# A change to a kernel

A Trainium2 kernel in raw Bass. Each change is traced through the code before it is run; then its result is given, and at the end why.

## The inputs

From the reference program:

~~~python
D_MODEL = 1024
BATCH = 1
SEQ = 512
DEPTH = 1
HEAD_DIM = 64
FOX_HEADS = 8
FOX_W = FOX_HEADS * HEAD_DIM
CONV_WIDTH = 512
CONV_K = 3
NSA_HEADS = 8
NSA_KV_GROUPS = 2
NSA_W = NSA_HEADS * HEAD_DIM
NSA_KV_W = NSA_KV_GROUPS * HEAD_DIM
CMP_LEN = 32
CMP_STRIDE = 16
SEL_LEN = 64
SEL_TOP = 16
WIN = 512
Q_BLOCK = 128
D_FF = 2816
FFN_CONV_K = 3
N_BRANCH = 3
EPS = 1e-6
NEG_INF = -1e30
FORCE_BONUS = 1e4
IN_SIZES = (D_MODEL, D_MODEL, D_MODEL,
            FOX_W, FOX_W, FOX_W, FOX_HEADS,
            CONV_WIDTH, CONV_WIDTH, CONV_WIDTH,
            NSA_W,
            NSA_KV_W, NSA_KV_W,
            NSA_KV_W, NSA_KV_W,
            NSA_KV_W, NSA_KV_W,
            NSA_HEADS * 3)
IN_DIM = sum(IN_SIZES)
FOX_F_OFFSET = 3 * D_MODEL + 3 * FOX_W
kernel_name = 'hybrid_fox_shortconv_nsa_block'
~~~

The reference program's inputs, by name, type and shape:

~~~text
x: float32 [1, 512, 1024]
norm_mix_g: float32 [1, 1024]
w_in: float32 [1, 1024, 7456]
b_in: float32 [1, 7456]
cmp_pe_k: float32 [1, 32, 64]
cmp_w1_k: float32 [1, 2048, 64]
cmp_w2_k: float32 [1, 64, 64]
cmp_pe_v: float32 [1, 32, 64]
cmp_w1_v: float32 [1, 2048, 64]
cmp_w2_v: float32 [1, 64, 64]
sc_conv_w: float32 [1, 3, 512]
w_br_a: float32 [1, 512, 1024]
w_br_b: float32 [1, 512, 1024]
w_br_c: float32 [1, 512, 1024]
w_o: float32 [1, 1024, 1024]
norm_ffn_g: float32 [1, 1024]
w_up: float32 [1, 1024, 5632]
ffn_conv_w: float32 [1, 3, 2816]
w_down: float32 [1, 2816, 1024]
norm_final_g: float32 [1024]
~~~

## The kernel

This version passes the check below. Parts that the changes do not touch are left out, as marked.

~~~python
import concourse.bass as bass
from concourse import mybir
from contextlib import ExitStack
D_MODEL = 1024
SEQ = 512
HEAD_DIM = 64
FOX_HEADS = 8
NSA_HEADS = 8
BR_W = 512
D_FF = 2816
CMP_LEN = 32
CMP_STRIDE = 16
EPS = 1e-6
NEG = -8e30
SCALE = HEAD_DIM ** -0.5
P128 = 128
KT = D_MODEL // P128
QT = SEQ // P128
FT = D_FF // P128
PAIRS = FOX_HEADS // 2
CH = KT * P128
O_GA, O_GB, O_GC = 0, D_MODEL, 2 * D_MODEL
O_FQ = 3 * D_MODEL
O_FK = O_FQ + BR_W
O_FV = O_FK + BR_W
O_FF = O_FV + BR_W
O_CB = O_FF + FOX_HEADS
O_CC = O_CB + BR_W
O_CX = O_CC + BR_W
O_NQ = O_CX + BR_W
O_KC = O_NQ + BR_W
O_VC, O_KS, O_VS, O_KW, O_VW = (O_KC + P128 * n for n in range(1, 6))
O_NG = O_VW + P128
C_GATE = 0
C_FQ, C_FK = 24, 28
C_CB, C_CC, C_CX = 32, 36, 40
C_NQ = 44
C_NK = 48
C_SC = 52
C_GMIX, C_GFFN = 64, 72
C_PEK = 80
N_COLS1 = C_PEK + CMP_LEN
C_FFN = 0
C_PEV = 3 * FT
N_COLS2 = C_PEV + CMP_LEN
N_FOX, T_FOX = 7, 7
N_CMP, T_CMP = N_FOX + 6 * PAIRS, T_FOX + 6 * PAIRS
N_NSA, T_NSA = N_CMP + 2, T_CMP + 2
N_MIX, T_MIX = N_NSA + 8 * PAIRS, T_NSA + 10 * PAIRS
N_WO, T_WO = N_MIX + 6, T_MIX + 10
N_UP, T_UP = N_WO + 8, T_WO + 8
N_DN, T_DN = N_UP + 2 * FT, T_UP + 2 * FT
N_END = N_DN + FT
NSA_TILES = (0, 1, 2, 3, 5, 6, 7, 9)
Z_FOX = (1, 1)
Z_CMP = tuple(z + 3 * PAIRS for z in Z_FOX)
Z_NSA = tuple(z + 1 for z in Z_CMP)
Z_MIX = tuple(z + 5 * PAIRS for z in Z_NSA)
Z_WO = tuple(z + 5 for z in Z_MIX)
Z_UP = tuple(z + 4 for z in Z_WO)
MIX_ORDER = (("gc", 6), ("yc", 0), ("yc", 2), ("gc", 7), ("yc", 4), ("yc", 6))
Y_DVE, Y_POOL = (0, 1, 2, 3, 6, 7), (4, 5)
Y_STORES = [(0, 1, 0), (0, 2, 1), (1, 1, 4), (0, 3, 2), (0, 4, 3), (1, 2, 5), (0, 5, 6), (0, 6, 7)]
N_BLK = SEQ // CMP_STRIDE
CZ_W = 2 * N_BLK + 2
P_LEN = [P128 * (i + 1) for i in range(QT)]
P_OFF = [0, 128, 384, 768]
P_ALL = sum(P_LEN)
T_LEN = [SEQ - P128 * j for j in range(QT)]
T_OFF = [0, 512, 1024, 896]
def hybrid_block(nc, x, norm_mix_g, w_in, b_in, cmp_pe_k, cmp_w1_k, cmp_w2_k, cmp_pe_v, cmp_w1_v,
                 cmp_w2_v, sc_conv_w, w_br_a, w_br_b, w_br_c, w_o, norm_ffn_g, w_up, ffn_conv_w,
                 w_down, norm_final_g, out):
    F = mybir.dt.float32
    R = mybir.dt.float32r
    ACT = mybir.ActivationFunctionType
    ALU = mybir.AluOpType
    AX = mybir.AxisListType
    ds = bass.ds
    w_in, b_in = w_in[0], b_in[0]
    w_o, w_up, w_down = w_o[0], w_up[0], w_down[0]
    w_br = [w_br_a[0], w_br_b[0], w_br_c[0]]
    with ExitStack() as ctx:
        def sb(name, shape, dt=F, scope=ctx):
            return scope.enter_context(nc.sbuf_tensor(name, shape, dt))
        def sem(name):
            return ctx.enter_context(nc.semaphore(name))
        raw = sb("raw", [P128, 2, CH])
        w_hi = sb("w_hi", [P128, 2, CH], R)
        w_lo = sb("w_lo", [P128, 2, CH], R)
        with ExitStack() as s:
            y_out = sb("y_out", [P128, 2 * QT, BR_W], F, s)
            y_raw = sb("y_raw", [P128, 2 * QT, BR_W], F, s)
        h_hi = sb("h_hi", [P128, KT, SEQ], R)
        h_lo = sb("h_lo", [P128, KT, SEQ], R)
        ident = sb("ident", [P128, P128])
        ones = sb("ones", [P128, P128])
        cols1 = sb("cols1", [P128, N_COLS1])
        cols2 = sb("cols2", [P128, N_COLS2])
        half_b = sb("half_b", [P128, 24])
        stat = sb("stat", [P128, 4, 4])
        eps_c = sb("eps_c", [P128, 1])
        act_cell = sb("act_cell", [P128, 5])
        wait_cell = sb("wait_cell", [P128, 5])
        with ExitStack() as s:
            x_in = sb("x_in", [P128, QT, D_MODEL], F, s)
            x_n = sb("x_n", [P128, QT, D_MODEL], F, s)
        with ExitStack() as s:
            v_f = sb("v_f", [P128, QT, BR_W], F, s)
            v2_f = sb("v2_f", [P128, QT, 2, P128], F, s)
        br_hi = sb("br_hi", [P128, 2 * PAIRS, SEQ], R)
        br_lo = sb("br_lo", [P128, 2 * PAIRS, SEQ], R)
        att = ExitStack()
        q_hi = sb("q_hi", [P128, SEQ], R, att)
        q_lo = sb("q_lo", [P128, SEQ], R, att)
        nk_hi = sb("nk_hi", [P128, 4, SEQ], R, att)
        nk_lo = sb("nk_lo", [P128, 4, SEQ], R, att)
        vn_hi = sb("vn_hi", [P128, 2, 2, QT, P128], R, att)
        vn_lo = sb("vn_lo", [P128, 2, 2, QT, P128], R, att)
# ... lines 120 to 152 left out
        with ExitStack() as s:
            fv_hi = sb("fv_hi", [P128, QT, BR_W], R, s)
            fv_lo = sb("fv_lo", [P128, QT, BR_W], R, s)
            vp_hi = sb("vp_hi", [P128, 2, QT, P128], R, s)
            vp_lo = sb("vp_lo", [P128, 2, QT, P128], R, s)
# ... lines 158 to 167 left out
            ng_t = sb("ng_t", [P128, QT, 32], F, s)
            vb = sb("vb", [P128, BR_W + 2 * P128], F, s)
            w1 = sb("w1", [P128, 2, CMP_STRIDE, 2, HEAD_DIM], F, s)
            w2k = sb("w2k", [HEAD_DIM, 2, P128], F, s)
# ... lines 172 to 193 left out
        v_t = sb("v_t", [P128, SEQ], F, ffn)
        g_out = sb("g_out", [P128, D_MODEL], F, ffn)
        ffn.close()
        S = [ctx.enter_context(nc.psum_tensor(f"s_bank{n}", [P128, SEQ], F)) for n in range(5)]
        O = ctx.enter_context(nc.psum_tensor("o_bank", [P128, SEQ], F))
        Z = [ctx.enter_context(nc.psum_tensor(f"z_bank{n}", [P128, SEQ], F)) for n in range(2)]
        banks = [*S, O, *Z]
        cum_dram = nc.dram_tensor("cum_scratch", [FOX_HEADS, SEQ], F, kind="Internal").ap()
        raw_loaded = [sem("raw_loaded0"), sem("raw_loaded1")]
# ... lines 203 to 234 left out
        exp_done = sem("exp_done")
        inv_ready = sem("inv_ready")
        normed = sem("normed")
        pt_ready = sem("pt_ready")
        pt_hi_done = sem("pt_hi_done")
        pt_lo_done = sem("pt_lo_done")
        pv_s_done = sem("pv_s_done")
        pv_done = sem("pv_done")
        o_hi_done = sem("o_hi_done"); o_lo_done = sem("o_lo_done")
        cz_ready = sem("cz_ready"); hid_done = sem("hid_done"); hid_ready = sem("hid_ready"); sel_ready = sem("sel_ready"); hid_sum = sem("hid_sum")
        gelu_done = sem("gelu_done")
        cmp_done = sem("cmp_done"); cmp_hi = sem("cmp_hi"); cmp_lo = sem("cmp_lo")
        c_scored = sem("c_scored"); c_step = sem("c_step"); c_exp = sem("c_exp")
        c_ready = sem("c_ready"); c_t = sem("c_t"); c_t_hi = sem("c_t_hi"); c_t_lo = sem("c_t_lo")
        alibi_ready = sem("alibi_ready"); alibi_scaled = sem("alibi_scaled")
        mixed_a = sem("mixed_a"); mix_done = sem("mix_done"); gb_used = sem("gb_used")
        yc_free = sem("yc_free")
        mix_hi = sem("mix_hi"); mix_lo = sem("mix_lo"); gc_done = sem("gc_done")
        xr_loaded = sem("xr_loaded"); xr_t = sem("xr_t"); xr_copied = sem("xr_copied");
        xg_hi = sem("xg_hi"); xg_lo = sem("xg_lo"); sq_done = sem("sq_done"); acc_done = sem("acc_done")
        ss_done = sem("ss_done"); rs_sqrt = sem("rs_sqrt"); rs_ready = sem("rs_ready")
        u_ready = sem("u_ready"); u_w2 = sem("u_w2"); u_step = sem("u_step"); u_silu = sem("u_silu")
        v_ready = sem("v_ready"); uv_done = sem("uv_done"); act_hi_done = sem("act_hi_done"); act_lo_done = sem("act_lo_done")
        down_done = sem("down_done"); x3_done = sem("x3_done"); x3_t = sem("x3_t")
        y_sqd = sem("y_sqd"); y_ms = sem("y_ms"); y_sqrt = sem("y_sqrt"); y_rs = sem("y_rs")
        g_loaded = sem("g_loaded")
        y_scaled = sem("y_scaled"); y_dve = sem("y_dve"); y_pool = sem("y_pool"); y_stored = sem("y_stored")
        neg_pre = sem("neg_pre")
        c_red = sem("c_red")
        eps_ready = sem("eps_ready")
        N_CONST = 23
        K_ORDER = (0, 2, 3, 4, 5, 6, 7, 1)
        x_bank = [banks[(k + 6) % KT] for k in range(KT)]
        def pt_part(tile, b):
            if b < 4:
                return tile[:, b // 2, SEQ * (b % 2):SEQ * (b % 2) + SEQ], S[b][:, :]
            return tile[:, :, 2 * SEQ:P_ALL], S[4][:, :].rearrange("p (a q) -> p a q", a=2)
        block = ctx.enter_context(nc.Block())
        w_k = w_in.rearrange("(k p) n -> p k n", p=P128)
        up_k = w_up.rearrange("(k p) n -> p k n", p=P128)
        wo_k = w_o.rearrange("(k p) n -> p k n", p=P128)
        @block.sync
        def _(sp):
            def view(slot, k):
                return raw[:, slot, :].rearrange("p (k m) -> p k m", k=k)
            def raw_free(n):
                if not isinstance(n, int) or n >= 2:
                    sp.wait_ge(lo_split, n - 1)
            def load8(n, slot, src, col):
                raw_free(n)
                for h in range(2):
                    sp.dma_start(view(slot, KT)[:, 4 * h:4 * h + 4, :],
                                 src[:, 4 * h:4 * h + 4, ds(col, P128)]).then_inc(raw_loaded[slot], 16)
            def load_nq(n, slot, t):
                raw_free(n)
                for g in range(2):
                    sp.dma_start(view(slot, KT)[:, :, 64 * g:64 * g + 64],
                                 w_k[:, :, ds(O_NQ + 256 * g + HEAD_DIM * t, HEAD_DIM)]).then_inc(raw_loaded[slot], 16)
            def load_ab(n, slot, m):
                raw_free(n)
                for b in range(2):
                    sp.dma_start(view(slot, KT)[:, 4 * b:4 * b + 4, :],
                                 w_br[b].rearrange("(k p) n -> p k n", p=P128)[:, :, ds(P128 * m, P128)]) \
                        .then_inc(raw_loaded[slot], 16)
# ... lines 299 to 318 left out
            def load_v(n):
                raw_free(n)
                for kk in range(2):
                    sp.dma_start(view(n % 2, 2)[:, kk, :], w_k[:, 2 * (n - 1) + kk, O_FV:O_FF]).then_inc(raw_loaded[n % 2], 16)
# ... lines 323 to 345 left out
            for n in range(5, N_FOX):
                raw_free(n)
                for b, o in enumerate((O_VS, O_VW)):
                    sp.dma_start(view(n % 2, 4)[:, :, P128 * b:P128 * b + P128],
                                 w_k[:, 4 * (n - 5):4 * (n - 5) + 4, o:o + P128]).then_inc(raw_loaded[n % 2], 16)
# ... lines 351 to 376 left out
            def load_yc(n, m):
                raw_free(n)
                for g in range(2):
                    sp.dma_start(view(n % 2, 4)[64 * g:64 * g + 64, :, :],
                                 w_br[2].rearrange("(g t d) n -> g d t n", g=2, d=HEAD_DIM)[g, :, :, P128 * m:P128 * (m + 2)]) \
                        .then_inc(raw_loaded[n % 2], 16)
            n = N_MIX
            for step in MIX_ORDER:
                if step[0] == "yc":
                    load_yc(n, step[1])
                else:
                    load8(n, n % 2, w_k, O_GC + P128 * step[1])
                n += 1
                if step == ("yc", 2):
                    sp.wait_ge(pv_done, 2 * PAIRS + 1)
                    for t in range(QT):
                        sp.dma_start(x_r[:, t, :], x_v[:, t, :]).then_inc(xr_loaded, 16)
            for m in range(KT):
                load8(n, n % 2, wo_k, P128 * m)
                n += 1
            with sp.Fori(0, FT) as i:
                load8(N_UP + 2 * i, 1, up_k, P128 * i)
                load8(N_UP + 2 * i + 1, 0, up_k, D_FF + P128 * i)
            def load_down(n, slot, j):
                raw_free(n)
                for h in range(2):
                    sp.dma_start(view(slot, 2)[:, h, :], w_down[ds(P128 * j, P128), BR_W * h:BR_W * h + BR_W]) \
                        .then_inc(raw_loaded[slot], 16)
            with sp.Fori(0, FT // 2) as i:
                load_down(N_DN + 2 * i, 1, 2 * i)
                load_down(N_DN + 2 * i + 1, 0, 2 * i + 1)
            sp.dma_start(g_out[:, :], norm_final_g.rearrange("(a n) -> a n", a=1).to_broadcast([P128, D_MODEL])).then_inc(g_loaded, 16)
            out_v = out[0].rearrange("(t p) n -> p t n", p=P128)
            for done, count, n in Y_STORES:
                sp.wait_ge((y_dve, y_pool)[done], count)
                t, h = n % QT, n // QT
                sp.dma_start(out_v[:, t, BR_W * h:BR_W * h + BR_W], y_out[:, n, :]).then_inc(y_stored, 16)
            sp.wait_ge(y_stored, 16 * 2 * QT)
        @block.gpsimd
        def _(pool):
            def split_lo(slot, n):
                pool.wait_ge(hi_split, n + 1)
                pool.tensor_tensor(w_lo[:, slot, :], raw[:, slot, :], w_hi[:, slot, :].bitcast(F), ALU.subtract) \
                    .then_inc(lo_split, 1)
            pool.memset(rows1[:, HEAD_DIM:P128], 0.0).then_inc(rows_zero, 1)
            pool.memset(rows2[:, HEAD_DIM:P128], 0.0).then_inc(rows_zero, 1)
            pool.memset(raw[:, 0, :], 0.0).then_inc(raw0_zero, 1)
            pool.memset(ident[:, :], 0.0).then_inc(consts, 1)
            pool.memset(ones[:, :], 1.0).then_inc(consts, 1)
            pool.wait_ge(consts, 1)
            pool.affine_select(out=ident[:, :], in_=ident[:, :], compare_op=ALU.not_equal, fill=1.0,
                               base=0, pattern=[[-1, P128]], channel_multiplier=1).then_inc(consts, 1)
            pool.memset(tri[:, :], 0.0).then_inc(consts, 1)
            pool.memset(f_one[:, :], 1.0).then_inc(consts, 1)
            pool.memset(c_mask[:, :, :, :], 1.0).then_inc(consts, 1)
            pool.iota(c_bias[:, :, :, :], [[-P128, QT], [0, 2], [CMP_STRIDE, CMP_LEN]], base=CMP_LEN - 1,
                      channel_multiplier=-1, allow_small_or_imprecise_dtypes=True).then_inc(consts, 1)
            pool.wait_ge(consts, 7)
            pool.affine_select(out=tri[:, :], in_=tri[:, :], compare_op=ALU.is_ge, fill=NEG,
                               base=0, pattern=[[-1, P128]], channel_multiplier=1).then_inc(consts, 1)
            pool.affine_select(out=c_mask[:, :, :, :], in_=c_mask[:, :, :, :], compare_op=ALU.is_ge, fill=0.0,
                               base=1 - CMP_LEN, pattern=[[P128, QT], [0, 2], [-CMP_STRIDE, CMP_LEN]],
                               channel_multiplier=1).then_inc(consts, 1)
            for a in range(2):
                pool.tensor_scalar(c_bias[:, :, a, :], c_bias[:, :, a, :], 0.5 ** (1 + 4 * a), None, ALU.mult).then_inc(consts, 1)
            pool.wait_ge(consts, 11)
            pool.affine_select(out=c_bias[:, :, :, :], in_=c_bias[:, :, :, :], compare_op=ALU.is_ge, fill=4 * NEG,
# ... lines 444 to 462 left out
            with pool.Fori(0, PAIRS) as i:
                n = N_FOX + 6 * i
                split_lo(0, n + 1)
                pool.wait_ge(pv_done, i + 1)
                for hl, (dst, src) in enumerate(((vp_hi, fv_hi), (vp_lo, fv_lo))):
                    for a in range(2):
                        pool.tensor_copy(dst[:, a, :, 64 * a:64 * a + 64],
                                         src[:, :, ds(P128 * i + 64 * a, 64)].bitcast(F)).then_inc(vpad, 1)
                split_lo(1, n + 2)
                pool.wait_ge(masked, i + 1)
                pool.wait_ge(fbias_loaded, 16 * i + 16)
                for a in range(2):
                    pool.tensor_tensor(f_diag[:, a, :, :], f_bias[:, a, :].rearrange("p (t m) -> p t m", m=P128),
                                       tri[:, :].rearrange("p (o m) -> p o m", o=1).to_broadcast([P128, QT, P128]), ALU.add) \
                        .then_inc(diag_ready, 1)
                split_lo(0, n + 3)
                split_lo(1, n + 4)
                split_lo(0, n + 5)
                split_lo(1, n + 6)
            assert N_NSA % 2 == 1 and N_END % 2 == 1
            for n in range(N_CMP + 1, N_NSA + 2):
                split_lo(n % 2, n)
            pool.wait_ge(masked, PAIRS + 1)
            pool.wait_ge(pv_done, PAIRS + 1)
            pool.wait_ge(conv_lo, PAIRS + 1)
            pool.wait_ge(cmp_done, 2)
            for a in range(2):
                pool.iota(alibi[:, a, :], [[1, SEQ]], base=P128 - SEQ, channel_multiplier=-1,
                          allow_small_or_imprecise_dtypes=True).then_inc(alibi_ready, 1)
            pool.wait_ge(alibi_ready, 2)
            pool.affine_select(out=alibi[:, :, :], in_=alibi[:, :, :], compare_op=ALU.is_ge, fill=64 * NEG,
                               base=SEQ - P128, pattern=[[0, 2], [-1, SEQ]], channel_multiplier=1).then_inc(alibi_ready, 1)
            with pool.Fori(0, (N_END - N_NSA - 2) // 2) as i:
                split_lo(1, N_NSA + 2 * i + 2)
                split_lo(0, N_NSA + 2 * i + 3)
            pool.wait_ge(g_loaded, 16)
            for c, n in enumerate(Y_POOL):
                pool.wait_ge(y_scaled, c + 1)
                h = n // QT
                pool.tensor_tensor(y_out[:, n, :], y_raw[:, n, :], g_out[:, BR_W * h:BR_W * h + BR_W], ALU.mult)                     .then_inc(y_pool, 1)
        @block.tensor
        def _(pe):
            def mm3(out, w, r, first, last):
                pe.matmul(out, w[0], r[0], start=first, stop=False)
                pe.matmul(out, w[0], r[1], start=False, stop=False)
                return pe.matmul(out, w[1], r[0], start=False, stop=last)
            def wt(slot, k, k_tiles=KT, m=0):
                wide = CH // k_tiles
                o = k * wide + m
                return w_hi[:, slot, o:o + P128], w_lo[:, slot, o:o + P128]
            def project(slot, z, n, z_count, act=(h_hi, h_lo), ready=None):
                pe.wait_ge(z_free[z], z_count)
                pe.wait_ge(lo_split, n + 1)
                for k in range(KT):
                    if ready:
                        pe.wait_ge(ready, k + 1)
                    mm = mm3(Z[z][:, :], wt(slot, k), (act[0][:, k, :], act[1][:, k, :]), k == 0, k == KT - 1)
                mm.then_inc(tile_done, 1)
            def branch(slot, z, n, z_count, br, k0):
                pe.wait_ge(z_free[z], z_count)
                pe.wait_ge(lo_split, n + 1)
                for k in range(PAIRS):
                    mm = mm3(Z[z][:, :], wt(slot, k0 + k), (br_hi[:, br + k, :], br_lo[:, br + k, :]), k == 0, k == PAIRS - 1)
                mm.then_inc(tile_done, 1)
            def scores(kh, kl, pair):
                def qk(heads, i, place):
                    for part in range(3):
                        for a in heads:
                            rows, toks = slice(64 * a, 64 * a + 64), slice(P128 * i, P128 * i + P128)
                            bank, col = place[a]
                            mm = pe.matmul(S[bank][:, col:col + P_LEN[i]], (q_hi, q_hi, q_lo)[part][rows, toks],
                                           (kh, kl, kh)[part][rows, 0:P_LEN[i]], start=(part == 0), stop=(part == 2))
                            if part == 2 and i != 2:
                                mm.then_inc(a1_scored if heads == (0,) else scored, 1)
# ... lines 537 to 544 left out
                def pt(a, j, bank, col):
                    for i in range(j, QT):
                        mm = pe.transpose(S[bank][:, col + P128 * (i - j):col + P128 * (i - j + 1)],
                                          p_f[:, a, P_OFF[i] + P128 * j:P_OFF[i] + P128 * (j + 1)], ident[:, :])
                    return mm
# ... lines 550 to 555 left out
            def product(vh, vl, pair, first, last):
                pe.wait_ge(pt_lo_done, 5 * pair + 5 + 1)
                for a in range(2):
                    for j in range(QT):
                        o = T_OFF[j]
                        mm = mm3(O[:, P128 * j:SEQ], (vh[:, a, j, :], vl[:, a, j, :]),
                                 (pt_hi[:, a, o:o + T_LEN[j]], pt_lo[:, a, o:o + T_LEN[j]]),
                                 first and a == 0 and j == 0, last and a == 1 and j == QT - 1)
                return mm
            for done in (pv_done, c_t):
                pe.sem_inc(done, 1)
            def x_tile(k, t):
                return pe.transpose(x_bank[k][:, P128 * t:P128 * t + P128], x_n[:, t, P128 * k:P128 * k + P128], ident[:, :])
# ... lines 569 to 582 left out
            pe.wait_ge(lo_split, 1)
            for c, k in enumerate(K_ORDER):
                pe.wait_ge(h_lo_done, c + 1)
                mm = mm3(Z[0][:, :], wt(0, k), (h_hi[:, k, :], h_lo[:, k, :]), c == 0, c == KT - 1)
            mm.then_inc(tile_done, 1)
            for n in range(1, 5):
                pe.wait_ge(lo_split, n + 1)
                for kk in range(2):
                    k = 2 * (n - 1) + kk
                    w = [p[:, n % 2, BR_W * kk:BR_W * kk + BR_W] for p in (w_hi, w_lo)]
                    for t in range(QT):
                        toks = slice(P128 * t, P128 * t + P128)
# ... lines 595 to 705 left out
            for m in range(KT):
# ... lines 707 to 711 left out
                project((N_WO + m) % 2, m % 2, N_WO + m, Z_WO[m % 2] + m // 2, (br_hi, br_lo),
                        None if m else mix_lo)
            project(1, 0, N_UP, Z_UP[0], ready=xg_lo)
            pe.wait_ge(acc_done, KT)
# ... lines 716 to 720 left out
            def down(slot, n, j, first, last):
                pe.wait_ge(lo_split, n + 1)
                pe.wait_ge(act_lo_done, j + 1 + 1)
                act = (act_hi[:, j, :], act_lo[:, j, :])
                for m in range(KT):
                    if first and m >= 6:
                        pe.wait_ge(z_free[m - 6], Z_UP[m - 6] + FT)
                    mm = mm3(banks[m][:, :], wt(slot, m), act, first, last)
                mm.then_inc(tile_done, 1)
            down(1, N_DN, 0, True, False)
# ... lines 731 to 735 left out
            def back(m, t):
                return pe.transpose(banks[QT * (m // 4) + t][:, P128 * (m % 4):P128 * (m % 4) + P128],
                                    x2[:, m, P128 * t:P128 * t + P128], ident[:, :])
            pe.wait_ge(lo_split, N_END)
            pe.wait_ge(act_lo_done, FT + 1)
            for m in range(KT):
                mm3(banks[m][:, :], wt((N_END - 1) % 2, m), (act_hi[:, FT - 1, :], act_lo[:, FT - 1, :]), False, True).then_inc(down_done, 1)
                if m == 5:
                    pe.wait_ge(x3_done, 4)
                    for t in range(QT):
                        for k in range(4):
                            mm = back(k, t)
                        mm.then_inc(x3_t, 1)
            pe.wait_ge(x3_done, KT - 1)
            for t in range(QT - 1):
# ... lines 751 to 753 left out
            for t in range(QT - 1):
                back(KT - 1, t).then_inc(x3_t, 1)
            for m in range(4, KT):
                mm = back(m, QT - 1)
            mm.then_inc(x3_t, 1)
        @block.scalar
        def _(act):
            def split_hi(slot, n, tiles):
                act.wait_ge(raw_loaded[slot], 32 * (n // 2) + 32)
                act.wait_ge(tile_done, tiles)
                act.activation(w_hi[:, slot, :], raw[:, slot, :], ACT.Copy).then_inc(hi_split, 1)
            def split_hi_in_loop(slot, loads, tiles):
                act.wait_ge(raw_loaded[slot], 32 * loads)
                act.wait_ge(tile_done, tiles)
                act.activation(w_hi[:, slot, :], raw[:, slot, :], ACT.Copy).then_inc(hi_split, 1)
            def evac_hi(dst, src, done, bias=0.0):
                act.activation(dst, src, ACT.Identity, bias=bias).then_inc(done, 1)
            def exponentials(pair):
                act.wait_ge(neg_ready, pair + 1)
                for a in range(2):
                    for i in range(QT):
                        t = p_f[:, a, P_OFF[i]:P_OFF[i] + P_LEN[i]]
                        act.activation(t, t, ACT.Exp, bias=neg_mx[:, a, i:i + 1], accum_out=p_sum[:, a, i:i + 1]).then_inc(exp_done, 1)
            def pt_high(pair):
                for b in range(5):
                    act.wait_ge(pt_ready, 5 * pair + b + 1)
                    dst, src = pt_part(pt_hi, b)
                    act.activation(dst, src, ACT.Copy).then_inc(pt_hi_done, 1)
            act.wait_ge(eps_ready, 1)
            act.activation(act_cell[:, 0:1], eps_c[:, :], ACT.Sqrt)
            for t in range(QT):
                act.wait_ge(x_loaded[t], 16)
                act.activation(x_n[:, t, :], x_in[:, t, :], ACT.Square, accum_out=stat[:, 0, t:t + 1]).then_inc(x_ss, 1)
                act.wait_ge(x_ss, t + 1)
                act.activation(stat[:, 2, t:t + 1], stat[:, 0, t:t + 1], ACT.Sqrt, bias=eps_c[:, :], scale=1.0 / D_MODEL).then_inc(x_sqrt, 1)
            split_hi(0, 0, 0)
            act.wait_ge(cols_ready, 2)
            for c, k in enumerate(K_ORDER):
                act.wait_ge(x_t, c + 1)
                act.activation(h_hi[:, k, :], x_bank[k][:, :], ACT.Copy, scale=cols1[:, C_GMIX + k:C_GMIX + k + 1]).then_inc(h_hi_done, 1)
                if c == 3:
                    split_hi(1, 1, 0)
# ... lines 796 to 804 left out
            act.wait_ge(ng_t_done, 1)
            act.activation(ng_t[:, :, :].rearrange("p t c -> p (t c)"), Z[1][:, 0:P128], ACT.Tanh, scale=0.5).then_inc(ng_tanh, 1)
            split_hi(0, 4, 3)
            split_hi(1, 5, 4)
            split_hi(0, 6, 5)
            for t in range(QT):
                act.wait_ge(vf_ready, t + 1)
                act.activation(fv_hi[:, t, :], v_f[:, t, :], ACT.Copy).then_inc(vf_hi, 1)
            split_hi(1, 7, 6)
            for z in range(2):
                act.wait_ge(z_free[z], 1)
            act.wait_ge(consts, N_CONST)
            for a in range(2):
                act.activation(vn_hi[:, :, a, :, 64 * a:64 * a + 64],
                               v2_f[:, :, :, 64 * a:64 * a + 64].rearrange("p t b d -> p b t d"), ACT.Copy).then_inc(v2_hi, 1)
            with act.Fori(0, PAIRS) as i:
                T, L = T_FOX + 6 * i, 3 * i
# ... lines 822 to 839 left out
                act.wait_ge(conv_t_done, i + 1)
                act.activation(conv_u[:, :], conv_t[:, 2:SEQ + 2], ACT.Copy, scale=cols1[:, ds(C_SC + 8 + i, 1)]).then_inc(conv_w2, 1)
                act.wait_ge(tile_done, T + 6)
                evac_hi(nk_hi[:, i, :], Z[1][:, :], nk_hi_done, cols1[:, ds(C_NK + i, 1)])
                act.wait_ge(conv_step, 3 * i + 3 + 1)
                act.activation(br_hi[:, PAIRS + i, :], conv_c[:, :], ACT.Copy).then_inc(conv_hi, 1)
                act.wait_ge(pv_done, i + 1 + 1)
                act.activation(br_hi[:, i, :], O[:, :], ACT.Copy).then_inc(o_hi_done, 1)
            def gate_c(m, z, tiles):
                act.wait_ge(tile_done, tiles)
                act.activation(g_c[:, m, :], Z[z][:, :], ACT.Tanh, bias=half_b[:, 16 + m:17 + m], scale=0.5).then_inc(z_free[z], 1)
            split_hi((N_CMP + 1) % 2, N_CMP + 1, T_CMP)
            act.wait_ge(vpad, 4 * PAIRS)
            gate_c(4, 0, T_CMP + 1)
            split_hi(N_NSA % 2, N_NSA, T_CMP + 1)
            act.activation(act_cell[:, 1:2], eps_c[:, :], ACT.Gelu_apprx_tanh)
            for b, dst in enumerate(([(hid_k[:, :], slice(0, 2 * N_BLK))],
                                     [(hid_v[:, g, N_BLK * g:N_BLK * g + N_BLK], slice(N_BLK * g, N_BLK * g + N_BLK)) for g in range(2)])):
                act.wait_ge(hid_sum, b + 1)
# ... lines 859 to 862 left out
            act.wait_ge(cmp_done, 1)
            act.activation(kc_hi[:, :], S[4][:, 0:2 * N_BLK], ACT.Copy).then_inc(cmp_hi, 1)
            act.wait_ge(cmp_done, 2)
            act.activation(vc_hi[:, :], O[0:64, 0:P128], ACT.Copy).then_inc(cmp_hi, 1)
            with act.Fori(0, PAIRS) as i:
                T, L = T_NSA + 10 * i, 4 * i + N_NSA // 2
# ... lines 869 to 873 left out
                def tanh_gate(dst, z, col):
                    act.activation(dst, Z[z][:, :], ACT.Tanh, bias=half_b[:, col], scale=0.5).then_inc(z_free[z], 1)
                act.wait_ge(z_free[1], z1 - 1)
                act.wait_ge(tile_done, T + 2)
# ... lines 878 to 888 left out
                act.wait_ge(c_t, i + 1 + 1)
                act.activation(c_pt_hi[:, :], O[0:64, :], ACT.Copy).then_inc(c_t_hi, 1)
                act.wait_ge(z_free[1], z1 + 2)
                act.wait_ge(tile_done, T + 6)
# ... lines 893 to 903 left out
                act.wait_ge(pv_done, PAIRS + i + 1 + 1)
                act.activation(c_hi[:, i, :], O[:, :], ACT.Copy).then_inc(o_hi_done, 1)
            def mix_high(m):
                act.wait_ge(mix_done, m + 1)
                act.activation(br_hi[:, m, :], mix[:, m, :], ACT.Copy, scale=0.5).then_inc(mix_hi, 1)
            n, tau = N_MIX, 0
            pending = []
# ... lines 911 to 924 left out
            for m in range(KT):
                split_hi((N_WO + m + 1) % 2, N_WO + m + 1, T_WO + m)
                act.wait_ge(xr_t, m + 1)
                act.activation(x2[:, m, :], S[m % 4][:, :], ACT.Copy).then_inc(xr_copied, 1)
                act.wait_ge(z_free[m % 2], Z_WO[m % 2] + m // 2 + 1)
                act.activation(h_hi[:, m, :], x2[:, m, :], ACT.Copy, scale=cols1[:, C_GFFN + m:C_GFFN + m + 1]).then_inc(xg_hi, 1)
            split_hi((N_UP + 1) % 2, N_UP + 1, T_UP)
            act.wait_ge(ss_done, 1)
            act.activation(rstd[:, :], S[4][:, :], ACT.Sqrt, bias=eps_c[:, :], scale=1.0 / D_MODEL).then_inc(rs_sqrt, 1)
            act.activation(act_cell[:, 3:4], eps_c[:, :], ACT.Silu)
            with act.Fori(0, FT) as i:
                T, L = T_UP + 2 * i, i + N_UP // 2
                split_hi_in_loop(1, L + 2, T + 1)
                act.wait_ge(u_ready, i + 1)
                act.wait_ge(act_lo_done, i + 1)
                act.activation(u_c[:, :], u_t[:, 2:SEQ + 2], ACT.Copy, scale=cols2[:, ds(C_FFN + 2 * FT + i, 1)]).then_inc(u_w2, 1)
                act.wait_ge(u_step, 2 * i + 2 + 1)
                act.activation(u_c[:, :], u_c[:, :], ACT.Silu).then_inc(u_silu, 1)
                split_hi_in_loop(0, L + 3, T + 2)
                act.wait_ge(uv_done, i + 1)
                act.activation(act_hi[:, i, :], u_c[:, :], ACT.Copy).then_inc(act_hi_done, 1)
            T, L = T_DN, N_DN // 2
            with act.Fori(0, FT // 2 - 1) as i:
                split_hi_in_loop(1, L + i + 2, T + 2 * i + 1)
                split_hi_in_loop(0, L + i + 3, T + 2 * i + 2)
            act.activation(act_cell[:, 4:5], eps_c[:, :], ACT.Sqrt)
            for n in range(2 * QT):
                act.wait_ge(x3_t, n + 1)
                act.activation(y_raw[:, n, :], banks[n][:, :], ACT.Square, accum_out=stat[:, n // QT, n % QT:n % QT + 1]).then_inc(y_sqd, 1)
            act.wait_ge(y_ms, 1)
            act.activation(stat[:, 2, :], stat[:, 2, :], ACT.Sqrt, bias=eps_c[:, :], scale=1.0 / D_MODEL).then_inc(y_sqrt, 1)
            act.wait_ge(y_rs, 1)
            act.wait_ge(y_sqd, 2 * QT)
            for n in Y_POOL:
                act.activation(y_raw[:, n, :], banks[n][:, :], ACT.Copy, scale=stat[:, 3, n % QT:n % QT + 1]).then_inc(y_scaled, 1)
        @block.vector
        def _(dve):
            def sub_lo(dst, src, bias, hi, done):
                dve.scalar_tensor_tensor(dst, src, bias, hi.bitcast(F), ALU.add, ALU.subtract).then_inc(done, 1)
            def pt_low(pair):
                for b in range(5):
                    dve.wait_ge(pt_hi_done, 5 * pair + b + 1)
                    if b == 0:
                        dve.wait_ge(pt_ready, 5 * pair + 5)
                    dst, src = pt_part(pt_lo, b)
                    hi, _ = pt_part(pt_hi, b)
                    dve.tensor_tensor(dst, src, hi.bitcast(F), ALU.subtract).then_inc(pt_lo_done, 1)
            score_at = {(0, 3): (0, 0, 1), (1, 3): (2, 0, 2), (0, 2): (1, 0, 3), (0, 0): (1, P_LEN[2], 3),
                        (1, 2): (3, 0, 4), (1, 0): (3, P_LEN[2], 4), (0, 1): (4, 0, 5), (1, 1): (4, P_LEN[1], 5)}
            def mask_tile(a, i, k0, k1, bias, top):
                bank, col, _ = score_at[a, i]
                return dve.tensor_tensor_reduce(p_f[:, a, P_OFF[i] + k0:P_OFF[i] + k1], S[bank][:, col + k0:col + k1],
                                                bias, SCALE, -3e38, ALU.add, ALU.max, top)
            def wait_scores(pair, a, i):
                n = score_at[a, i][2]
                if (a, i) in ((0, 3), (0, 2), (1, 3), (1, 2), (0, 1)):
                    dve.wait_ge(scored, 5 * pair + n)
                    dve.memset(wait_cell[:, n - 1:n], 0.0)
            def invert(pair):
                dve.wait_ge(exp_done, 8 * pair + 8)
                dve.reciprocal(p_inv[:, :, :], p_sum[:, :, :]).then_inc(inv_ready, 1)
            def normalise(pair):
                for a in range(2):
                    for i in range(QT):
                        t = p_f[:, a, P_OFF[i]:P_OFF[i] + P_LEN[i]]
                        op = dve.tensor_scalar(t, t, p_inv[:, a, i:i + 1], None, ALU.mult)
                op.then_inc(normed, 1)
            for done in (pt_lo_done, o_lo_done, masked, conv_step, conv_lo, gb_used, act_lo_done, u_step):
                dve.sem_inc(done, 1)
            dve.memset(eps_c[:, :], EPS).then_inc(eps_ready, 1)
            for t in range(QT):
                dve.wait_ge(x_sqrt, t + 1)
                dve.reciprocal(stat[:, 3, t:t + 1], stat[:, 2, t:t + 1]).then_inc(x_rs, 1)
                dve.wait_ge(x_rs, t + 1)
                dve.tensor_scalar(x_n[:, t, :], x_in[:, t, :], stat[:, 3, t:t + 1], None, ALU.mult).then_inc(x_normed, 1)
            dve.wait_ge(cols_t, 1)
            dve.tensor_copy(cols1[:, :], Z[1][:, 0:N_COLS1]).then_inc(cols_ready, 1)
            dve.tensor_copy(cols2[:, :], Z[1][:, P128:P128 + N_COLS2]).then_inc(cols_ready, 1)
            dve.wait_ge(cols_ready, 1)
            dve.tensor_scalar(half_b[:, :], cols1[:, C_GATE:C_GATE + 24], 0.5, None, ALU.mult)
            for c, k in enumerate(K_ORDER):
                dve.wait_ge(h_hi_done, c + 1)
                dve.scalar_tensor_tensor(h_lo[:, k, :], x_bank[k][:, :], cols1[:, C_GMIX + k:C_GMIX + k + 1],
# ... lines 1008 to 1016 left out
            dve.wait_ge(fe_step, 5)
            dve.tensor_scalar(fe[:, :], fe[:, :], -1.0 / SCALE, None, ALU.mult).then_inc(fe_step, 1)
            dve.wait_ge(ng_tanh, 1)
            dve.tensor_scalar(gates[:, :, :, :], ng_t[:, :, FOX_HEADS:32].rearrange("p t (h b) -> p b h t", b=3),
# ... lines 1021 to 1023 left out
            for t in range(QT):
                dve.tensor_tensor(v_f[:, t, :], S[t][:, :], vb[:, 0:BR_W], ALU.add).then_inc(vf_ready, 1)
            for t in range(QT):
                dve.wait_ge(vf_hi, t + 1)
                dve.tensor_tensor(fv_lo[:, t, :], v_f[:, t, :], fv_hi[:, t, :].bitcast(F), ALU.subtract).then_inc(vf_lo, 1)
            dve.wait_ge(tile_done, N_FOX)
            for t, bank in enumerate((S[4], O, Z[0], Z[1])):
                dve.tensor_tensor(v2_f[:, t, :, :].rearrange("p b d -> p (b d)"), bank[:, 0:256], vb[:, BR_W:BR_W + 256], ALU.add) \
                    .then_inc((v2_ready, v2_ready, *z_free)[t], 1)
            for z in range(2):
# ... lines 1034 to 1039 left out
            with dve.Fori(0, PAIRS) as i:
                T = T_FOX + 6 * i
# ... lines 1042 to 1056 left out
                dve.wait_ge(neg_pre, i + 1)
                dve.tensor_scalar(neg_mx[:, :, :], mx[:, :, :], -1.0, None, ALU.mult).then_inc(neg_ready, 1)
                invert(i)
                dve.wait_ge(inv_ready, i + 1)
# ... lines 1061 to 1092 left out
            for h in range(2):
                dve.tensor_scalar(sel[:, h, :], ident[0:CZ_W, h:h + 2 * N_BLK], ident[0:CZ_W, 2 * N_BLK + h:2 * N_BLK + h + 1],
                                  None, ALU.add).then_inc(sel_ready, 1)
            for b in range(2):
                dve.wait_ge(hid_done, b + 1)
# ... lines 1098 to 1103 left out
            for a in range(2):
                dve.tensor_scalar(alibi[:, a, :], alibi[:, a, :], 0.5 ** (1 + 4 * a) / SCALE, None, ALU.mult).then_inc(alibi_scaled, 1)
            dve.wait_ge(alibi_scaled, 2)
            with dve.Fori(0, PAIRS) as i:
                T = T_NSA + 10 * i
                z0, z1 = Z_NSA[0] + 5 * i, Z_NSA[1] + 5 * i
                def softmax_scores(pair):
                    for a, t in score_at:
                        wait_scores(pair, a, t)
                        op = mask_tile(a, t, 0, P_LEN[t], alibi[:, a, SEQ - P_LEN[t]:SEQ], mx[:, a, t:t + 1])
                    op.then_inc(masked, 1)
                    dve.wait_ge(masked, pair + 1 + 1)
                    dve.tensor_scalar(neg_mx[:, :, :], mx[:, :, :], -1.0, None, ALU.mult).then_inc(neg_ready, 1)
                def gate_inv(pair, br):
                    invert(pair)
                    dve.wait_ge(inv_ready, pair + (pair - PAIRS) + 1)
                    g = gates[:, br, :, :].rearrange("p (a h) t -> p a h t", a=2)[:, :, ds(i, 1), :] \
                        .rearrange("p a h t -> p a (h t)")
                    dve.tensor_tensor(p_inv[:, :, :], p_inv[:, :, :], g, ALU.mult).then_inc(inv_ready, 1)
                    dve.wait_ge(inv_ready, pair + (pair - PAIRS) + 2)
# ... lines 1124 to 1151 left out
                def gated(m, t, z_a, z_b):
                    dve.wait_ge(z_free[1], z_a)
                    dve.wait_ge(tile_done, t + 1)
                    dve.scalar_tensor_tensor(mix[:, m, :], g_a[:, :], 1.0, Z[1][:, :], ALU.add, ALU.mult).then_inc(z_free[1], 1)
                    dve.wait_ge(z_free[0], z_b)
                    dve.wait_ge(tile_done, t + 2)
                    dve.scalar_tensor_tensor(g_b[:, :], g_b[:, :], 1.0, Z[0][:, :], ALU.add, ALU.mult).then_inc(z_free[0], 1)
                    dve.wait_ge(z_free[1], z_a + 1)
                    dve.wait_ge(z_free[0], z_b + 1)
                    dve.tensor_tensor(mix[:, m, :], mix[:, m, :], g_b[:, :], ALU.add).then_inc(gb_used, 1)
# ... lines 1162 to 1167 left out
                dve.wait_ge(masked, PAIRS + 2 * i + 2 + 1)
                dve.tensor_scalar(alibi[:, :, :], alibi[:, :, :], 0.5, None, ALU.mult).then_inc(c_step, 1)
                dve.tensor_scalar(c_bias[:, :, :, :], c_bias[:, :, :, :], 0.5, None, ALU.mult).then_inc(c_step, 1)
                dve.wait_ge(c_step, 5 * i + 5)
                gate_inv(PAIRS + 2 * i + 1, 2)
# ... lines 1173 to 1208 left out
                if m:
                    dve.wait_ge(sq_done, m)
                    dve.tensor_tensor(x_acc[:, :], x_acc[:, :], x_sq[:, :], ALU.add).then_inc(acc_done, 1)
            dve.memset(u_t[:, 0:2], 0.0).then_inc(rs_ready, 1)
            dve.wait_ge(rs_sqrt, 1)
            dve.reciprocal(rstd[:, :], rstd[:, :]).then_inc(rs_ready, 1)
            dve.wait_ge(rs_ready, 2)
            with dve.Fori(0, FT) as i:
                T = T_UP + 2 * i
                dve.wait_ge(u_step, 2 * i + 1)
                dve.wait_ge(tile_done, T + 1)
                dve.tensor_tensor(u_t[:, 2:SEQ + 2], Z[0][:, :], rstd[:, :], ALU.mult).then_inc(z_free[0], 1)
                dve.wait_ge(z_free[0], Z_UP[0] + i + 1)
                dve.memset(u_t[:, 0:2], 0.0).then_inc(u_ready, 1)
                dve.wait_ge(u_w2, i + 1)
                for tap in (1, 0):
                    dve.scalar_tensor_tensor(u_c[:, :], u_t[:, tap:SEQ + tap], cols2[:, ds(C_FFN + FT * tap + i, 1)], u_c[:, :],
                                             ALU.mult, ALU.add).then_inc(u_step, 1)
                    dve.wait_ge(u_step, 2 * i + 2 - tap + 1)
                dve.wait_ge(tile_done, T + 2)
                dve.tensor_tensor(v_t[:, :], Z[1][:, :], rstd[:, :], ALU.mult).then_inc(z_free[1], 1)
                dve.wait_ge(z_free[1], Z_UP[1] + i + 1)
                dve.wait_ge(u_silu, i + 1)
                dve.tensor_tensor(u_c[:, :], u_c[:, :], v_t[:, :], ALU.mult).then_inc(uv_done, 1)
                dve.wait_ge(act_hi_done, i + 1)
                dve.tensor_tensor(act_lo[:, i, :], u_c[:, :], act_hi[:, i, :].bitcast(F), ALU.subtract).then_inc(act_lo_done, 1)
            for m in range(KT):
                dve.wait_ge(down_done, m + 1)
                dve.tensor_tensor(x2[:, m, :], banks[m][:, :], x2[:, m, :], ALU.add).then_inc(x3_done, 1)
            dve.wait_ge(y_sqd, 2 * QT)
            dve.tensor_tensor(stat[:, 2, :], stat[:, 0, :], stat[:, 1, :], ALU.add).then_inc(y_ms, 1)
            dve.wait_ge(y_sqrt, 1)
            dve.reciprocal(stat[:, 3, :], stat[:, 2, :]).then_inc(y_rs, 1)
            dve.wait_ge(y_rs, 1)
            dve.wait_ge(g_loaded, 16)
            for n in Y_DVE:
                h = n // QT
                dve.scalar_tensor_tensor(y_out[:, n, :], banks[n][:, :], stat[:, 3, n % QT:n % QT + 1],
                                         g_out[:, BR_W * h:BR_W * h + BR_W], ALU.mult, ALU.mult).then_inc(y_dve, 1)
_INS = ["x", "norm_mix_g", "w_in", "b_in", "cmp_pe_k", "cmp_w1_k", "cmp_w2_k", "cmp_pe_v", "cmp_w1_v",
        "cmp_w2_v", "sc_conv_w", "w_br_a", "w_br_b", "w_br_c", "w_o", "norm_ffn_g", "w_up", "ffn_conv_w",
        "w_down", "norm_final_g"]
def kernel(**inputs):
    import numpy as np
    import concourse.bacc as bacc
    from concourse import mybir
    from concourse.bass_utils import run_bass_kernel_spmd
    nc = bacc.Bacc("TRN2", target_bir_lowering=False, num_devices=1, dynamic_dma_scratch_size=1024)
    arrays, args = {}, []
    for name in _INS:
        a = np.ascontiguousarray(inputs[name])
        arrays[f"in_{name}"] = a
        args.append(nc.dram_tensor(f"in_{name}", a.shape, mybir.dt.from_np(a.dtype), kind="ExternalInput").ap())
    out = nc.dram_tensor("out_0", (1, SEQ, D_MODEL), mybir.dt.float32, kind="ExternalOutput").ap()
    hybrid_block(nc, *args, out)
    r = run_bass_kernel_spmd(nc, [arrays], core_ids=[0])
    return r.results[0]["out_0"]
~~~

## The check

Each version is built for the chip and then run in the instruction-level simulator with its race detector on. The run must end, and the outputs must be finite and agree with the reference within bounds. A version can fail by a data race, a semaphore race, a deadlock, NaN or inf, wrong values, a read of memory that it has not written, or a refusal by the build. The simulator fills memory that was never written with NaN and refuses most reads of bytes that still belong to an earlier tile.

## Change 1, to the kernel above

~~~diff
--- before.py
+++ after.py
@@ -59,8 +59,8 @@
 Z_WO = tuple(z + 5 for z in Z_MIX)
 Z_UP = tuple(z + 4 for z in Z_WO)
 MIX_ORDER = (("gc", 6), ("yc", 0), ("yc", 2), ("gc", 7), ("yc", 4), ("yc", 6))
-Y_DVE, Y_POOL = (0, 1, 2, 3, 6, 7), (4, 5)
-Y_STORES = [(0, 1, 0), (0, 2, 1), (1, 1, 4), (0, 3, 2), (0, 4, 3), (1, 2, 5), (0, 5, 6), (0, 6, 7)]
+Y_DVE, Y_ACT = (0, 1, 2, 3, 4), (5, 6, 7)
+Y_STORES = ((0, 2, 0, 2), (1, 2, 5, 7), (0, 4, 2, 4), (0, 5, 4, 5), (1, 3, 7, 8))
 N_BLK = SEQ // CMP_STRIDE
 CZ_W = 2 * N_BLK + 2
 P_LEN = [P128 * (i + 1) for i in range(QT)]
@@ -90,7 +90,7 @@
         w_lo = sb("w_lo", [P128, 2, CH], R)
         with ExitStack() as s:
             y_out = sb("y_out", [P128, 2 * QT, BR_W], F, s)
-            y_raw = sb("y_raw", [P128, 2 * QT, BR_W], F, s)
+            y_sq = sb("y_sq", [P128, 2 * QT, BR_W], F, s)
         h_hi = sb("h_hi", [P128, KT, SEQ], R)
         h_lo = sb("h_lo", [P128, KT, SEQ], R)
         ident = sb("ident", [P128, P128])
@@ -258,7 +258,7 @@
         down_done = sem("down_done"); x3_done = sem("x3_done"); x3_t = sem("x3_t")
         y_sqd = sem("y_sqd"); y_ms = sem("y_ms"); y_sqrt = sem("y_sqrt"); y_rs = sem("y_rs")
         g_loaded = sem("g_loaded")
-        y_scaled = sem("y_scaled"); y_dve = sem("y_dve"); y_pool = sem("y_pool"); y_stored = sem("y_stored")
+        y_gained = sem("y_gained"); y_dve = sem("y_dve"); y_act = sem("y_act"); y_stored = sem("y_stored")
         neg_pre = sem("neg_pre")
         c_red = sem("c_red")
         eps_ready = sem("eps_ready")
@@ -407,11 +407,11 @@
                 load_down(N_DN + 2 * i + 1, 0, 2 * i + 1)
             sp.dma_start(g_out[:, :], norm_final_g.rearrange("(a n) -> a n", a=1).to_broadcast([P128, D_MODEL])).then_inc(g_loaded, 16)
             out_v = out[0].rearrange("(t p) n -> p t n", p=P128)
-            for done, count, n in Y_STORES:
-                sp.wait_ge((y_dve, y_pool)[done], count)
-                t, h = n % QT, n // QT
-                sp.dma_start(out_v[:, t, BR_W * h:BR_W * h + BR_W], y_out[:, n, :]).then_inc(y_stored, 16)
-            sp.wait_ge(y_stored, 16 * 2 * QT)
+            for done, count, n0, n1 in Y_STORES:
+                sp.wait_ge((y_dve, y_act)[done], count)
+                t, h = n0 % QT, n0 // QT
+                sp.dma_start(out_v[:, t:t + n1 - n0, BR_W * h:BR_W * h + BR_W], y_out[:, n0:n1, :]).then_inc(y_stored, 16)
+            sp.wait_ge(y_stored, 16 * len(Y_STORES))
         @block.gpsimd
         def _(pool):
             def split_lo(slot, n):
@@ -495,11 +495,6 @@
             with pool.Fori(0, (N_END - N_NSA - 2) // 2) as i:
                 split_lo(1, N_NSA + 2 * i + 2)
                 split_lo(0, N_NSA + 2 * i + 3)
-            pool.wait_ge(g_loaded, 16)
-            for c, n in enumerate(Y_POOL):
-                pool.wait_ge(y_scaled, c + 1)
-                h = n // QT
-                pool.tensor_tensor(y_out[:, n, :], y_raw[:, n, :], g_out[:, BR_W * h:BR_W * h + BR_W], ALU.mult)                     .then_inc(y_pool, 1)
         @block.tensor
         def _(pe):
             def mm3(out, w, r, first, last):
@@ -950,13 +945,13 @@
             act.activation(act_cell[:, 4:5], eps_c[:, :], ACT.Sqrt)
             for n in range(2 * QT):
                 act.wait_ge(x3_t, n + 1)
-                act.activation(y_raw[:, n, :], banks[n][:, :], ACT.Square, accum_out=stat[:, n // QT, n % QT:n % QT + 1]).then_inc(y_sqd, 1)
+                act.activation(y_sq[:, n, :], banks[n][:, :], ACT.Square, accum_out=stat[:, n // QT, n % QT:n % QT + 1]).then_inc(y_sqd, 1)
             act.wait_ge(y_ms, 1)
             act.activation(stat[:, 2, :], stat[:, 2, :], ACT.Sqrt, bias=eps_c[:, :], scale=1.0 / D_MODEL).then_inc(y_sqrt, 1)
             act.wait_ge(y_rs, 1)
-            act.wait_ge(y_sqd, 2 * QT)
-            for n in Y_POOL:
-                act.activation(y_raw[:, n, :], banks[n][:, :], ACT.Copy, scale=stat[:, 3, n % QT:n % QT + 1]).then_inc(y_scaled, 1)
+            for n in Y_ACT:
+                act.wait_ge(y_gained, n + 1)
+                act.activation(y_out[:, n, :], y_out[:, n, :], ACT.Copy, scale=stat[:, 3, n % QT:n % QT + 1]).then_inc(y_act, 1)
         @block.vector
         def _(dve):
             def sub_lo(dst, src, bias, hi, done):
@@ -1232,19 +1227,30 @@
                 dve.tensor_tensor(u_c[:, :], u_c[:, :], v_t[:, :], ALU.mult).then_inc(uv_done, 1)
                 dve.wait_ge(act_hi_done, i + 1)
                 dve.tensor_tensor(act_lo[:, i, :], u_c[:, :], act_hi[:, i, :].bitcast(F), ALU.subtract).then_inc(act_lo_done, 1)
-            for m in range(KT):
+            def add_residual(m):
                 dve.wait_ge(down_done, m + 1)
                 dve.tensor_tensor(x2[:, m, :], banks[m][:, :], x2[:, m, :], ALU.add).then_inc(x3_done, 1)
+            def gain(n):
+                h = n // QT
+                dve.wait_ge(x3_t, n + 1)
+                dve.tensor_tensor(y_out[:, n, :], banks[n][:, :], g_out[:, BR_W * h:BR_W * h + BR_W], ALU.mult).then_inc(y_gained, 1)
+            for m in range(6):
+                add_residual(m)
+            dve.wait_ge(g_loaded, 16)
+            for n in range(2):
+                gain(n)
+            for m in range(6, KT):
+                add_residual(m)
+            for n in range(2, 2 * QT):
+                gain(n)
             dve.wait_ge(y_sqd, 2 * QT)
             dve.tensor_tensor(stat[:, 2, :], stat[:, 0, :], stat[:, 1, :], ALU.add).then_inc(y_ms, 1)
             dve.wait_ge(y_sqrt, 1)
             dve.reciprocal(stat[:, 3, :], stat[:, 2, :]).then_inc(y_rs, 1)
             dve.wait_ge(y_rs, 1)
-            dve.wait_ge(g_loaded, 16)
+            dve.wait_ge(y_gained, 2 * QT)
             for n in Y_DVE:
-                h = n // QT
-                dve.scalar_tensor_tensor(y_out[:, n, :], banks[n][:, :], stat[:, 3, n % QT:n % QT + 1],
-                                         g_out[:, BR_W * h:BR_W * h + BR_W], ALU.mult, ALU.mult).then_inc(y_dve, 1)
+                dve.tensor_scalar(y_out[:, n, :], y_out[:, n, :], stat[:, 3, n % QT:n % QT + 1], None, ALU.mult).then_inc(y_dve, 1)
 _INS = ["x", "norm_mix_g", "w_in", "b_in", "cmp_pe_k", "cmp_w1_k", "cmp_w2_k", "cmp_pe_v", "cmp_w1_v",
         "cmp_w2_v", "sc_conv_w", "w_br_a", "w_br_b", "w_br_c", "w_o", "norm_ffn_g", "w_up", "ffn_conv_w",
         "w_down", "norm_final_g"]
~~~

### Trace

**1. The diff, hunk by hunk.**
- Constants: `Y_DVE` = 0..4, `Y_ACT` = 5, 6, 7; `Y_STORES` becomes five ranges (done, count, n0, n1).
- `y_raw` is renamed `y_sq`, same shape [128, 8, 512] fp32.
- Semaphores `y_scaled` and `y_pool` become `y_gained` and `y_act`.
- SP: five DMAs `y_out[:, n0:n1, :]` to `out_v`; the final wait on `y_stored` is 80.
- Pool: the tail is removed, with its waits on `g_loaded` and `y_scaled`.
- ACT: Square writes `y_sq` from `banks[n]`. The wait on `y_sqd` is removed. `y_out[:, n, :]` is scaled in place for n = 5..7 after `y_gained`, incrementing `y_act`.
- DVE: new `gain(n)` reads PSUM `banks[n]` and `g_out`, and writes `y_out`. The order is residuals 0..5, gain 0 and 1, residuals 6 and 7, gains 2..7. A final `tensor_scalar` runs in place after `y_gained` ≥ 8.

**2. What `x3_t` counts.** `back(m, t)` writes `banks[QT * (m // 4) + t]`.
- At m == 5, after `pe.wait_ge(x3_done, 4)`, groups t = 0..3 fill banks 0..3 and raise `x3_t` to 1..4.
- `back(KT - 1, t).then_inc(x3_t, 1)` for t = 0..2 gives 5, 6, 7 (banks 4..6). The last loop gives 8 (bank 7).

So `x3_t` ≥ n+1 means bank n holds tokens t = n % 4 and columns h = n // 4. Lines 751 to 753 are left out; nothing below rests on them.

**3. Two readers of bank n.** ACT runs:

`act.wait_ge(x3_t, n + 1)` then `act.activation(y_sq[:, n, :], banks[n][:, :], ACT.Square, ...)`, incrementing `y_sqd`.

DVE runs in `gain`:

`dve.wait_ge(x3_t, n + 1)` then `dve.tensor_tensor(y_out[:, n, :], banks[n][:, :], g_out[...], ALU.mult)`.

Both read all 128 partitions and all 512 columns of the same bank. Does anything order `gain(n)` against Square n?

- n = 0: DVE's waits before `gain(0)` are `down_done` 1..6 (PE), `g_loaded` 16 (DMA) and `x3_t` 1 (PE). PE's own waits in this stretch are `lo_split`, `act_lo_done` and `x3_done`; none follows a Square. ACT's only wait before Square 0 is `x3_t` 1. PE raises `down_done` to 6 before the m == 5 transposes, so `x3_t` = 1 comes later. DVE can be parked on it together with ACT, and one increment releases both.
- n = 1: both wait on `x3_t` ≥ 2 only.
- n = 4: DVE has added `down_done` 7 and 8, both from PE, and both engines wait on `x3_t` ≥ 5.
- n = 7: both are released by `x3_t` = 8, the last PE increment, so the two reads start together.

`y_sqd` is the only signal from the Squares to DVE. `dve.wait_ge(y_sqd, 2 * QT)` stands after all eight gains. In the other direction, ACT waits on `y_gained` only after its eight Squares.

In the old code DVE read the banks after `y_sqd` ≥ 8. Its final reads (0..3, 6, 7) were disjoint from ACT's (4, 5). That ordering is gone.

The Trainium skill, "PSUM — Partial Sum Buffer", states that two different engines on one bank and quadrant at once raise a collision error. A ScalarE read against a VectorE read is included, and colliding readers mostly get wrong data. Eight unordered ACT/DVE pairs now exist, the first on bank 0 (`S[0]`).

**4. Deadlock from the new DVE order?**
- `gain(0)` needs `x3_t` 1, which needs `x3_done` 4. Residuals 0..3 precede it on DVE.
- Residuals 4 and 5 need `down_done` 5 and 6, issued on PE before its `x3_done` wait.
- Residuals 6 and 7 need `down_done` 7 and 8. These follow the four transpose groups with no printed wait in between.
- `pe.wait_ge(x3_done, KT - 1)` needs residual 6, which comes after gains 0 and 1 (`x3_t` 1, 2) and before `gain(4)`.
- `gain(7)` needs `x3_t` 8, and all eight `x3_done` increments precede `gain(2)`.

The chain has no cycle. `g_loaded` comes from SP's DMA after the `load_down` loop, whose waits on `lo_split` do not depend on the tail.

**5. PE writes against the gains.** PE writes banks 6 and 7 (down) while `gain(0)` and `gain(1)` read banks 0 and 1. The second-half transposes write banks 4..7 while gains 2 and 3 read banks 2 and 3. `gain(n)` waits for bank n's final write through `x3_t`. The banks are disjoint in each overlap, and no bank is written again after its gain.

**6. First write of `y_out`, moved earlier.** `y_out` and `y_sq` sit in a closed scope, and `h_hi` and `h_lo` are allocated right after it.
- Sizes: `y_out` is 8·512·4 = 16384 B per partition, and `h_hi` is 8·512·4 = 16384 B. If the space is reused, `y_out` lies over `h_hi`.
- The last printed readers of `h_hi` are the up-projection matmuls. They are followed on PE by the transpose that raises `x3_t`. The Trainium skill, "TensorE: Matmul & The Clock Gate", says matmuls start and end in program order.
- `x3_t` ≥ 1 therefore covers those reads. The Square's write to `y_sq` uses the same wait as before.

All eight slices of `y_out` are written under that name by `gain` before any read of them.

**7. In-place scaling.**
- DVE: `dve.wait_ge(y_gained, 2 * QT)` orders its own gains before `tensor_scalar` on n = 0..4. `dve.wait_ge(y_rs, 1)` covers `stat[:, 3, :]`.
- ACT: gains increment in order 0..7 from one engine, so `y_gained` ≥ 6, 7, 8 covers n = 5, 6, 7. `act.wait_ge(y_rs, 1)` covers the scale.
- The slices of the two engines are disjoint.
- The removed `y_sqd` wait guarded the rewrite of `y_raw`, which no longer occurs. Pool's removed waits guarded only its removed ops.

**8. Stores by hand.**
- (0, 2, 0, 2): `y_dve` ≥ 2; n 0, 1; t 0:2; h 0.
- (1, 2, 5, 7): `y_act` ≥ 2; n 5, 6; t 1:3; h 1.
- (0, 4, 2, 4): `y_dve` ≥ 4; n 2, 3; t 2:4; h 0.
- (0, 5, 4, 5): `y_dve` ≥ 5; n 4; t 0; h 1.
- (1, 3, 7, 8): `y_act` ≥ 3; n 7; t 3; h 1.

Every slice is stored once and no range crosses h. Five DMAs give 5·16 = 80, equal to `16 * len(Y_STORES)`. Only that full count is waited on.

**9. Values and operands.** The result is (bank · g) · rstd instead of (bank · rstd) · g, which differs by fp32 rounding only. `gain` has one PSUM input, which VectorE may have. The pointer scalars are fp32 [128, 1] in SBUF. The semaphore count and SBUF use are unchanged.

**10. Weighing.** Counts, stores, legality, space and liveness close on printed lines. Step 3 does not close: ACT's Square and DVE's `gain` read the same PSUM bank with only the shared `x3_t` wait. The missing order is present on every schedule. What remains uncertain is whether the detector reports a read against a read in PSUM; values in the simulator would otherwise be right. The forecast is a PSUM bank conflict, first at `banks[0]` between Square 0 and `gain(0)`, reported as a data race.

Verdict before the run: it fails with a data race (chance of passing: 12 in 100).

### Result

The version failed with a data race.

~~~text
PsumBankConflict: PSUM bank conflict (core 0): Activation READ(s_bank0) and the earlier DVE READ(s_bank0) both use PSUM bank 0, partitions 0-31, and nothing orders them: the earlier instruction is DVE instruction #883 and engine Activation is only synchronized with DVE instructions through #880.
Prior Instruction I-3950 : DVE TensorTensor wait:S[x3_t]>=1 out=[dt.float32@y_out_set:[[4096, 128], [1, 512]]] in=[dt.float32@s_bank0_set:[[512, 128], [1, 512]], dt.float32@g_out_set:[[1024, 128], [1, 512]]] op=AluOpType.mult  update:S[y_gained]++1
Current Instruction I-3155 : ACT Activation wait:S[x3_t]>=1 out=[dt.float32@y_sq_set:[[4096, 128], [1, 512]], dt.float32@stat_set:[[16, 128], [1, 1]]] in=[dt.float32@s_bank0_set:[[512, 128], [1, 512]], 0, 1, 0] func=ActivationFunctionType.Square  update:S[y_sqd]++1
~~~

## Trying a fix

Step 3 found this fault: DVE instruction #883, `gain(0)`, and ACT's Square 0 both read `s_bank0` after `x3_t` >= 1, with Activation synchronized only through DVE #880. All eight banks need an order; waiting on `y_sqd` in `gain(n)` supplies it without holding back any Square.

~~~diff
--- before.py
+++ after.py
@@ -1233,5 +1233,5 @@
             def gain(n):
                 h = n // QT
-                dve.wait_ge(x3_t, n + 1)
+                dve.wait_ge(y_sqd, n + 1)
                 dve.tensor_tensor(y_out[:, n, :], banks[n][:, :], g_out[:, BR_W * h:BR_W * h + BR_W], ALU.mult).then_inc(y_gained, 1)
             for m in range(6):
~~~

Square n raises `y_sqd` to n + 1 after its own `x3_t` wait, so `gain(n)` follows both the last transpose into bank n and ACT's read. The old tail read banks behind `y_sqd` alone. No cycle appears: no Square waits on `y_gained`, and Squares 0 and 1 need only `x3_t` 1 and 2. The remaining risk is a fault hidden in the in-place scaling, the merged stores or the earlier write of `y_out`, all of which closed on paper. Chance of passing: 91 in 100.

The patched version passed the check.

The run confirms that waiting on `y_sqd` orders each bank's two reads; the patched version was not run on a chip. The patch cures the fault and gives up the overlap of `gain(n)` with Square n. "without holding back any Square" is false: residual 6 stands behind `gain(1)`, and Square 4 needs `x3_t` 5, which PE raises after `x3_done` 7. A wait on `y_gained` before each Square was another place.

## Why change 1 failed

The deciding rule is in the Trainium skill, "PSUM — Partial Sum Buffer": two engines must not touch one bank and quadrant at once, read against read included. Before the change, `dve.wait_ge(y_sqd, 2 * QT)` kept DVE's reads of the transposed banks behind all eight Squares. A chip could be harmed too if the two reads overlap (not run): the same page reports the collision error and mostly wrong data.

The trace in hindsight. Step 3 decided it and holds. Step 2 says that nothing below rests on the left-out lines 751 to 753, which is false: the later steps on PE's waits do. At n = 7 step 3 also says that the two reads start together, which the code does not show: `x3_t` = 8 releases both waits, but either engine may still be at an earlier instruction. The reads are only unordered, which is enough for the fault. The result settles the doubt of step 10: the detector does report two PSUM reads from different engines. Steps 2 and 4 take the `x3_t` counts 5 to 8 and the absence of a wait cycle across left-out PE lines; the reported pair needs only count 1, while the pass of the patched version bears out that the waits end. Step 6 treated `y_out` over `h_hi` only as a possible case and counted only printed readers; the patched version passed with that early write in place.

To carry over. When an access to a PSUM bank is moved, list every access that another engine makes to the same bank and quadrant, reads included, and check that waits on completion order each pair, directly or through a third engine. A shared wait on the matmul's semaphore orders both after the write, but not against each other.
